# A change to a kernel

A Trainium2 kernel in raw Bass. Each change is traced through the code before it is run; then its result is given, and at the end why.

## The inputs

From the reference program:

~~~python
D_MODEL = 1024
BATCH = 1
SEQ = 256
DEPTH = 2
N_MIXERS = 2
N_ATTN_LAYERS = (DEPTH + 1) // 2
N_SGU_LAYERS = DEPTH // 2
N_HEADS = 16
N_KV_HEADS = 4
HEAD_DIM = 64
Q_PER_KV = N_HEADS // N_KV_HEADS
WINDOW = 128
BLOCK = 128
Q_DIM = N_HEADS * HEAD_DIM
KV_DIM = N_KV_HEADS * HEAD_DIM
QKV_DIM = Q_DIM + 2 * KV_DIM
ALIBI_MAX_BIAS = 8.0
CHUNK = 128
SGU_HALF = 3 * D_MODEL
N_SGU_GROUPS = 8
SGU_GROUP_DIM = SGU_HALF // N_SGU_GROUPS
D_FF = 2816
CONV_WIDTH = 3
EPS = 1e-6
DEPTH_2 = 1
D_SSM = D_MODEL
SSM_HEAD_DIM = 64
SSM_HEADS = D_SSM // SSM_HEAD_DIM
SSM_GROUPS = 2
SSM_STATE = 128
CONV_WIDTH_2 = 5
D_XBC = D_SSM + 2 * SSM_GROUPS * SSM_STATE
ATTN_HEAD_DIM = 64
ATTN_HEADS = D_MODEL // ATTN_HEAD_DIM
ATTN_KV_HEADS = 4
D_ATTN = ATTN_HEADS * ATTN_HEAD_DIM
D_KV = ATTN_KV_HEADS * ATTN_HEAD_DIM
D_MIX = D_SSM + D_ATTN
D_FF_2 = 4 * D_MODEL
IN_SIZES = (D_SSM, D_XBC, 2 * SSM_HEADS, D_ATTN, D_KV, D_KV)
D_IN = sum(IN_SIZES)
_drawn_inputs = setup_inputs
def setup_inputs(seed=0):
    out = dict(first_inputs(seed))
    for name, value in second_inputs(seed + 1).items():
        if name != "x":
            out[name + "_2"] = value
    return out
def setup_inputs(seed=0):
    import zlib
    import numpy as np
    out = dict(_drawn_inputs(seed))
    spreads = {}
    factors = {'sgu_ln_g': 3.365,
     'sgu_ln_b': 8.0,
     'ffn_conv_b': 3.192,
     'conv_b_2': 8.0,
     'd_skip_2': 5.5,
     'ssm_norm_2': 2.898,
     'attn_sink_2': 8.0,
     'norm_mlp_post_2': 3.059}
    for name, (base, spread) in spreads.items():
        noise = np.random.default_rng([zlib.crc32(name.encode()), seed]).standard_normal(out[name].shape)
        drawn = base * np.exp(spread * noise) if base else spread * noise
        out[name] = __import__('jax').numpy.asarray(drawn.astype(out[name].dtype))
    for name, factor in factors.items():
        out[name] = (out[name] * factor).astype(out[name].dtype)
    return out
~~~

## The kernel

This version passes the check below. Parts that the changes do not touch are left out, as marked.

~~~python
import math
from collections import namedtuple
import concourse.bass as bass
import numpy as np
from concourse import mybir
F32 = mybir.dt.float32
F32R = mybir.dt.float32r
ACT = mybir.ActivationFunctionType
ALU = mybir.AluOpType
AX = mybir.AxisListType
P = 128
SEQ = 256
TT = SEQ // P
D = 1024
KT = D // P
EPS = 1e-6
HEADS, KV_HEADS, DH = 16, 4, 64
REP = HEADS // KV_HEADS
QT = HEADS * DH // P
KVT = KV_HEADS * DH // P
QKT = QT + KVT
QK_ORDER = [t for g in range(KVT) for t in (QT + g, *range(REP * g, REP * g + REP))]
SLOPE = [2.0 ** (-8.0 * (h + 1) / HEADS) for h in range(HEADS)]
FT = 2816 // P
SG = 3072
SGT = SG // P
SGC = SG // 512
GROUPS = 8
XT = 1536 // P
MT = 4096 // P
RING = 6
WARM = (4, 4, 5, 3, 2)
UNIT = 1024
N_QKV1 = 0
N_WO1 = N_QKV1 + QT + KVT + 2
N_FFN0 = N_WO1 + KT
N_SGV = N_FFN0 + 3 * FT
N_SGU = N_SGV + 4 * SGC
N_SGO = N_SGU + SGT
N_FFN1 = N_SGO + SGT
N_MIX = N_FFN1 + 3 * FT
N_Z = N_MIX + XT + QT + KVT + 2
N_WO2 = N_Z + KT
N_MLP = N_WO2 + 2 * KT
# ... lines 45 to 50 left out
C_LN = C_XBC + XT * 6
COLS = C_LN + SGT * 2
M_SINK1, M_SINK2, M_BV, M_DTB, M_ALOG, M_SKIP, M_BS, MISC = np.cumsum(
    [0, HEADS, HEADS, KV_HEADS * DH, 2 * HEADS, 2 * HEADS, HEADS, GROUPS * P]).tolist()
# ... lines 55 to 61 stand in the diff
        return nc.alloc_semaphore(name)
    def signals(prefix, names):
        return namedtuple(prefix, names)(*(sem(f"{prefix}_{name}") for name in names.split()))
    raw = sb("raw", [P, RING, UNIT])
    w_hi = sb("w_hi", [P, RING, UNIT], F32R)
    w_lo = sb("w_lo", [P, RING, UNIT], F32R)
# ... lines 68 to 90 left out
    ident, le, gt, ge, lt, one = (tab[:, o:o + P] for o in (T_ID, T_LE, T_GT, T_GE, T_LT, T_ONE))
    ybuf = cut(0, TT, D)
    junk = cut(2048, D)
    raw_loaded = [sem(f"raw_loaded{s}") for s in range(RING)]
    hi_done = sem("hi_done")
    lo_done = sem("lo_done")
    unit_used = sem("unit_used")
    x_loaded, ident_loaded, cols_loaded = sem("x_loaded"), sem("ident_loaded"), sem("cols_loaded")
# ... lines 99 to 104 stand in the diff
        if n >= RING:
            act.wait_ge(unit_used, n - RING + 1 + RING * i)
        act.activation(w_hi[:, s, :], raw[:, s, :], ACT.Copy).then_inc(hi_done, 1)
    def lo_of(dve, n, i=0):
        s = n % RING
        dve.wait_ge(hi_done, n + 1 + RING * i)
        dve.tensor_tensor(w_lo[:, s, :], raw[:, s, :], w_hi[:, s, :].bitcast(F32),
                          ALU.subtract).then_inc(lo_done, 1)
    act_at, dve_at = [0], [0]
    def hi_to(act, n):
        while act_at[0] <= min(n, UNITS - 1):
            hi_of(act, act_at[0])
            act_at[0] += 1
    def lo_to(dve, n):
        while dve_at[0] <= min(n, UNITS - 1):
            lo_of(dve, dve_at[0])
            dve_at[0] += 1
    def three(pe, o, l_hi, l_lo, r_hi, r_lo, first, last):
        pe.matmul(o, l_hi, r_hi, start=first, stop=False)
        pe.matmul(o, l_hi, r_lo, start=False, stop=False)
        return pe.matmul(o, l_lo, r_hi, start=False, stop=last)
    def features(pe, n, o, i=0, pre=None):
        s = n % RING
        pe.wait_ge(lo_done, n + 1 + RING * i)
        for k in range(KT):
            if pre is not None:
                pe.wait_ge(pre.lo, KT * pre.n + k + 1)
            c = slice(k * P, (k + 1) * P)
            mm = three(pe, o, w_hi[:, s, c], w_lo[:, s, c], a_hi[:, k, :], a_lo[:, k, :],
                       k == 0, k == KT - 1)
        mm.then_inc(unit_used, 1)
    def tokens(pe, n, o, k0, nk, width, i=0, pre=None):
        s = n % RING
        pe.wait_ge(lo_done, n + 1 + RING * i)
        for k in range(nk):
            if pre is not None:
                pe.wait_ge(pre.lo, KT * pre.n + k0 + k + 1)
            c = slice(k * width, (k + 1) * width)
            for tt in range(TT):
                t = slice(tt * P, (tt + 1) * P)
                mm = three(pe, o[tt], a_hi[:, k0 + k, t], a_lo[:, k0 + k, t],
                           w_hi[:, s, c], w_lo[:, s, c], k0 + k == 0, k0 + k == KT - 1)
        mm.then_inc(unit_used, 1)
    def accumulate(pe, n, slot, first, last, i=0):
        s = n % RING
        pe.wait_ge(lo_done, n + 1 + RING * i)
        for tt in range(TT):
            t = slice(tt * P, (tt + 1) * P)
            for a, b, f, z in ((a_hi, w_hi, first, False), (a_hi, w_lo, False, False),
                               (a_lo, w_hi, False, last)):
# ... lines 155 to 158 left out
    pre_sems = signals("pre", "sum mean root inv scaled turned hi lo")
    post_sems = signals("post", "sum mean root inv scaled turned hi lo")
    add_sems = signals("update", "biased term added")
    Norm = namedtuple("Norm", "n sum mean root inv scaled turned hi lo")
    Update = namedtuple("Update", "n post pre biased term added")
    def turn_pe(pe, q, base=4):
        for k in range(KT):
            if k % 4 == 0:
                pe.wait_ge(q.scaled, 2 * TT * q.n + TT * (k // 4 + 1))
            for tt in range(TT):
                mm = pe.transpose(turned(k, base)[:, tt * P:(tt + 1) * P], ybuf[:, tt, k * P:(k + 1) * P], ident)
            if k % 2:
                mm.then_inc(q.turned, 1)
    def keep_warm(pe, products, *after):
        pe.wait_ge(*after)
        for _ in range(products):
            pe.matmul(ps[:, 7, 0:P], ident, ident, start=True, stop=True)
    def keep_warm_update(pe, u):
        for tt in range(TT):
            keep_warm(pe, WARM[0], u.post.sum, TT * u.n + tt + 1)
        keep_warm(pe, WARM[1], u.post.inv, u.n + 1)
        for tt in range(TT):
            keep_warm(pe, WARM[2], u.added, TT * u.n + tt + 1)
        for tt in range(TT):
            keep_warm(pe, WARM[3], u.pre.sum, TT * u.pre.n + tt + 1)
    def norm_squares(act, q, view, done, c0):
        for tt in range(TT):
            act.wait_ge(*done(tt))
            if tt:
                act.wait_ge(q.sum, TT * q.n + tt)
            act.activation(junk[:, :], view(tt), ACT.Square,
                           accum_out=st[:, c0 + tt:c0 + tt + 1]).then_inc(q.sum, 1)
    def norm_root(act, q, c0):
        act.wait_ge(q.mean, q.n + 1)
        act.activation(st[:, c0 + 4:c0 + 6], st[:, c0 + 2:c0 + 4], ACT.Sqrt).then_inc(q.root, 1)
    def norm_act(act, q, view, done, c0):
        norm_squares(act, q, view, done, c0)
        norm_root(act, q, c0)
    def norm_mean(dve, q, c0):
        dve.wait_ge(q.sum, TT * (q.n + 1))
        dve.tensor_scalar(st[:, c0 + 2:c0 + 4], st[:, c0:c0 + 2], 1.0 / D, EPS,
                          ALU.mult, ALU.add).then_inc(q.mean, 1)
    def norm_inverse(dve, q, c0):
        dve.wait_ge(q.root, q.n + 1)
        dve.reciprocal(st[:, c0 + 6:c0 + 8], st[:, c0 + 4:c0 + 6]).then_inc(q.inv, 1)
        dve.wait_ge(q.inv, q.n + 1)
    def norm_dve(dve, q, c0):
        norm_mean(dve, q, c0)
        norm_inverse(dve, q, c0)
    def scale_dve(dve, q, c0, src):
        for h in range(2):
            c = slice(h * D // 2, (h + 1) * D // 2)
            for tt in range(TT):
                dve.tensor_scalar(ybuf[:, tt, c], src[:, tt, c], st[:, c0 + 6 + tt:c0 + 7 + tt], None,
                                  ALU.mult).then_inc(q.scaled, 1)
# ... lines 214 to 217 left out
    def halves_act(act, q, g, base=4, tiles=range(KT)):
        for k in tiles:
            act.wait_ge(q.turned, KT // 2 * q.n + k // 2 + 1)
            act.activation(a_hi[:, k, :], turned(k, base), ACT.Copy, scale=gain(g, k)).then_inc(q.hi, 1)
    def halves_dve(dve, q, g, base=4):
        for k in range(KT):
            dve.wait_ge(q.hi, KT * q.n + k // 2 * 2 + 2)
            dve.scalar_tensor_tensor(a_lo[:, k, :], turned(k, base), gain(g, k),
                                     a_hi[:, k, :].bitcast(F32), ALU.mult,
                                     ALU.subtract).then_inc(q.lo, 1)
    def update(n, pre):
        return Update(n, Norm(n, *post_sems), pre, *add_sems)
    acc = [ps[:, 2 * tt:2 * tt + 2, :].rearrange("p a b -> p (a b)") for tt in range(TT)]
    def update_act(act, u, n_last, g, bias, following):
        hi_to(act, n_last + RING - 1)
        act.preload_act_table(ACT.Sqrt)
        if bias:
            norm_act(act, u.post, lambda tt: ybuf[:, tt, :], lambda tt: (u.biased, tt + 1), 0)
        else:
            norm_act(act, u.post, lambda tt: acc[tt],
                     lambda tt: (u.term, TT * u.n + 1) if tt else (unit_used, n_last + 1), 0)
        if g is None:
            return
        norm_act(act, u.pre, lambda tt: x[:, tt, :], lambda tt: (u.added, TT * u.n + tt + 1), 8)
        act.preload_act_table(following)
        halves_act(act, u.pre, g)
    def update_dve(dve, u, n_last, g, r, bias):
        lo_to(dve, n_last + RING - 1)
        dve.wait_ge(row_loaded[r % 2], 16 * (r // 2 + 1))
        dve.wait_ge(unit_used, n_last + 1)
        if bias is not None:
            dve.wait_ge(row_loaded[bias % 2], 16 * (bias // 2 + 1))
            for tt in range(TT):
                dve.tensor_tensor(ybuf[:, tt, :], acc[tt], row[:, bias % 2, :],
                                  ALU.add).then_inc(u.biased, 1)
            for tt in range(TT):
                dve.wait_ge(u.post.sum, TT * u.n + tt + 1)
                dve.tensor_tensor(ybuf[:, tt, :], ybuf[:, tt, :], row[:, r % 2, :],
                                  ALU.mult).then_inc(u.term, 1)
        else:
            for n, tt in enumerate((1, 0)):
                if n:
                    dve.wait_ge(u.post.sum, TT * u.n + 1)
                dve.tensor_tensor(ybuf[:, tt, :], acc[tt], row[:, r % 2, :], ALU.mult).then_inc(u.term, 1)
# ... lines 262 to 267 stand in the diff
        if g is None:
            return
        norm_dve(dve, u.pre, 8)
        scale_dve(dve, u.pre, 8, x)
        halves_dve(dve, u.pre, g)
    F_CV, F_GL, F_PR = cut(3072, 2, SEQ), cut(3584, 2, SEQ), cut(4096, 2, SEQ)
    def ffn_sems(name):
        return signals(name, "copied conv gelu product hi lo")
# ... lines 276 to 279 left out
    def ffn_in_pe(pe, f, n0, t, i=0, first=False):
        b = t % 2
        if not first:
            pe.wait_ge(f.product, t - 1 + 2 * i)
# ... lines 284 to 289 left out
    def ffn_pe(pe, f, n0, pre):
        for n in range(2):
            features(pe, n0 + n, ps[:, n, 0:SEQ], pre=pre)
        ffn_in_pe(pe, f, n0, 1, first=True)
# ... lines 294 to 302 left out
    def ffn_act_step(act, f, n0, t, i, split):
# ... lines 304 to 308 left out
        split(0)
        act.wait_ge(f.conv, 3 * t + 3 + 6 * i)
        if t >= 2:
            act.wait_ge(f.product, t - 1 + 2 * i)
        act.activation(F_GL[:, b, :], F_CV[:, b, :], ACT.Gelu_apprx_tanh).then_inc(f.gelu, 1)
        split(1)
        act.wait_ge(f.product, t + 1 + 2 * i)
# ... lines 316 to 318 left out
        split(2)
    def ffn_dve_step(dve, f, n0, layer, t, i, split):
# ... lines 321 to 332 left out
                                     ALU.mult, ALU.add).then_inc(f.conv, 1)
        split(0)
        split(1)
        dve.wait_ge(f.gelu, t + 1 + 2 * i)
        dve.wait_ge(unit_used, f_g(n0, t) + 2 + RING * i)
        dve.tensor_tensor(F_PR[:, b, :], F_GL[:, b, :], ps[:, f_banks(t, i)[1], 0:SEQ],
                          ALU.mult).then_inc(f.product, 1)
        split(2)
        dve.wait_ge(f.hi, t + 1 + 2 * i)
        dve.tensor_tensor(a_lo[:, KT + b, :], F_PR[:, b, :], a_hi[:, KT + b, :].bitcast(F32),
                          ALU.subtract).then_inc(f.lo, 1)
    def ffn_run(eng, step, half_of, half_to, at, n0):
        half_to(eng, n0 + 5)
        step(0, 0, lambda j: half_to(eng, n0 + 6 + min(j, 1)))
        step(1, 0, lambda j: half_to(eng, n0 + 8 + j))
        with eng.Fori(0, (FT - 2) // 2) as i:
            for t in (2, 3):
                step(t, i, lambda j, t=t: half_of(eng, f_g(n0, t) + 6 + j, i))
        at[0] = n0 + 8 + 3 * (FT - 1)
    def ffn_act(act, f, n0):
        ffn_run(act, lambda t, i, s: ffn_act_step(act, f, n0, t, i, s), hi_of, hi_to, act_at, n0)
    def ffn_dve(dve, f, n0, layer):
        ffn_run(dve, lambda t, i, s: ffn_dve_step(dve, f, n0, layer, t, i, s), lo_of, lo_to, dve_at, n0)
    A_Q, A_K, A_V = cut(3072, QT, SEQ), cut(5120, KVT, SEQ), cut(5632, TT, KV_HEADS * DH)
    def qk_bank(j):
        return 4 + j % 4 if j else 0
    def qk1_pe(pe, j, pre=None):
        if j >= 4:
            pe.wait_ge(at1.qk, j - 3)
        features(pe, N_QKV1 + j, ps[:, qk_bank(j), 0:SEQ], pre=pre)
    def v1_pe(pe):
        pe.wait_ge(at1.qk, QKT - 2)
        for h in range(2):
            tokens(pe, N_QKV1 + QKT + h, [ps[:, 6, 0:256], ps[:, 7, 0:256]], 4 * h, 4, 256)
    def qk1_dve(dve, j):
# ... lines 368 to 370 left out
        dve.tensor_scalar(dst, ps[:, qk_bank(j), 0:SEQ], cols[:, C_BQK + j:C_BQK + j + 1],
                          1.0 if is_k else DH ** -0.5, ALU.add, ALU.mult).then_inc(at1.qk, 1)
    def v1_dve(dve):
        dve.wait_ge(unit_used, N_QKV1 + QKT + 2)
        for tt in range(TT):
            dve.tensor_tensor(A_V[:, tt, :], ps[:, 6 + tt, 0:256], misc[:, M_BV:M_BV + 256],
                              ALU.add).then_inc(at1.v, 1)
    A_S, A_PT = cut(6144, 3, REP, 512), cut(14336, 2, 512)
    def attn_plan(first):
        seen = [[0], [0, 1]] if first else [[0, 1], [0, 1]]
        at, off = [], 0
# ... lines 382 to 385 left out
    def attn_sems(name):
        return signals(name, "qk v scores biased stat exp den norm0 norm1 turned copied out hi lo")
    AttnPe = namedtuple("AttnPe", "scores turn values")
    AttnAct = namedtuple("AttnAct", "exponentials copy high")
    AttnDve = namedtuple("AttnDve", "maxima divide low")
    def attn_pe(pe, q, first):
        seen, at, width = attn_plan(first)
        def scores(g, r):
            half = slice(64 * (g % 2), 64 * (g % 2) + 64)
            if g >= 1:
                pe.wait_ge(q.biased, REP * (g - 1) + r + 1)
            for b in range(TT):
                keys = seen[b]
                mm = pe.matmul(ps[:, r, at[b]:at[b] + P * len(keys)],
                               A_Q[half, REP * (g // 2) + r, b * P:(b + 1) * P],
                               A_K[half, g // 2, keys[0] * P:(keys[-1] + 1) * P],
                               start=True, stop=True)
            mm.then_inc(q.scores, 1)
        def turn(h):
            g, r = h // REP, h % REP
            pe.wait_ge(q.norm0, g + 1)
            pe.wait_ge(q.norm1, g + 1)
            if h >= 2:
                pe.wait_ge(q.copied, h - 1)
            for j in range(width // P):
                mm = pe.transpose(ps[:, 4 + h % 2, j * P:(j + 1) * P],
                                  A_S[:, g % 3, r, j * P:(j + 1) * P], ident)
            mm.then_inc(q.turned, 1)
# ... lines 414 to 427 left out
        return AttnPe(scores, turn, values)
    stq = sb("stq", [P, 2, 7, 2 * REP])
    def attn_act(act, q, first):
        seen, at, width = attn_plan(first)
        def exponentials(g, heads=range(REP)):
            if heads[0] == 0:
                act.wait_ge(q.stat, 5 * g + 5)
                if g >= 2:
                    act.wait_ge(q.den, 2 * g - 3)
                act.activation(stq[:, g % 2, 3, :], stq[:, g % 2, 2, :], ACT.Exp).then_inc(q.exp, 1)
            for r in heads:
                for b in range(TT):
                    s = A_S[:, g % 3, r, at[b]:at[b] + P * len(seen[b])]
                    k = b * REP + r
                    act.activation(s, s, ACT.Exp, bias=stq[:, g % 2, 1, k:k + 1],
                                   accum_out=stq[:, g % 2, 4, k:k + 1]).then_inc(q.exp, 1)
        def copy(h):
            act.wait_ge(q.turned, h + 1)
            act.activation(A_PT[:, h % 2, 0:width], ps[:, 4 + h % 2, 0:width],
                           ACT.Copy).then_inc(q.copied, 1)
# ... lines 448 to 452 left out
        return AttnAct(exponentials, copy, high)
    def attn_normalise(eng, q, first, g, b, done):
        seen, at, width = attn_plan(first)
        s = A_S[:, g % 3, :, at[b]:at[b] + P * len(seen[b])]
# ... lines 457 to 464 stand in the diff
        dist = tab[:, T_D1:T_D1 + width] if first else tab[:, T_D2:T_D2 + width]
        def maxima(g):
            if g >= 3:
                dve.wait_ge(q.turned, REP * (g - 2))
            if g >= 2:
                dve.wait_ge(q.exp, 9 * (g - 1))
            stat = lambda k: stq[:, g % 2, k, :]
            for r in range(REP):
                h = REP * g + r
                dve.wait_ge(q.scores, h + 1)
                dve.scalar_tensor_tensor(A_S[:, g % 3, r, 0:width], dist, -SLOPE[h],
                                         ps[:, r, 0:width], ALU.mult, ALU.add).then_inc(q.biased, 1)
            dve.wait_ge(q.biased, REP * (g + 1))
            for b in range(TT):
                dve.tensor_reduce(stat(0)[:, b * REP:(b + 1) * REP],
                                  A_S[:, g % 3, :, at[b]:at[b] + P * len(seen[b])],
                                  AX.X, ALU.max).then_inc(q.stat, 1)
            dve.wait_ge(q.stat, 5 * g + 2)
            sink = misc[:, m_sink + REP * g:m_sink + REP * (g + 1)]
            both = sink.rearrange("p (a r) -> p a r", a=1).to_broadcast([P, TT, REP])
            two = lambda k: stat(k).rearrange("p (b r) -> p b r", b=TT)
            dve.tensor_tensor(two(0), two(0), both, ALU.max).then_inc(q.stat, 1)
            dve.wait_ge(q.stat, 5 * g + 3)
            dve.tensor_scalar(stat(1), stat(0), -1.0, None, ALU.mult).then_inc(q.stat, 1)
            dve.tensor_tensor(two(2), both, two(0), ALU.subtract).then_inc(q.stat, 1)
        def divide(g):
            stat = lambda k: stq[:, g % 2, k, :]
            dve.wait_ge(q.exp, 9 * (g + 1))
            dve.tensor_tensor(stat(5), stat(4), stat(3), ALU.add).then_inc(q.den, 1)
            dve.wait_ge(q.den, 2 * g + 1)
            if g >= 2:
                dve.wait_ge(q.norm0, g - 1)
                dve.wait_ge(q.norm1, g - 1)
            dve.reciprocal(stat(6), stat(5)).then_inc(q.den, 1)
            attn_normalise(dve, q, first, g, 0, q.norm0)
        def low(g):
            dve.wait_ge(q.hi, g + 1)
            t = KT + 2 * g
            dve.tensor_tensor(a_lo[:, t:t + 2, :].rearrange("p a b -> p (a b)"), ps[:, 6 + g % 2, :],
                              a_hi[:, t:t + 2, :].rearrange("p a b -> p (a b)").bitcast(F32),
                              ALU.subtract).then_inc(q.lo, 1)
        return AttnDve(maxima, divide, low)
# ... lines 507 to 512 stand in the diff
            if j == 5:
                pe.wait_ge(at1.qk, 5)
                for r in range(REP):
                    at.scores(0, r)
            if j == 7:
                for r in range(REP):
                    at.scores(1, r)
            qk1_pe(pe, j, None if j else first)
        v1_pe(pe)
        pe.wait_ge(at1.qk, QKT)
        for r in range(REP):
            at.scores(2, r)
# ... lines 525 to 540 stand in the diff
        hi_to(act, N_QKV1 + 10)
        at.exponentials(0)
        hi_to(act, N_QKV1 + 13)
        at.exponentials(1)
        hi_to(act, N_WO1 + RING - 1)
        for g in range(KV_HEADS):
            for r in range(REP):
                at.copy(REP * g + r)
                if r and g + 2 < KV_HEADS:
                    at.exponentials(g + 2, ([0], [1], [2, 3])[r - 1])
            at.high(g)
    def attn1_dve(dve):
        at = attn_dve(dve, at1, True, M_SINK1)
        for j in range(5):
            lo_to(dve, N_QKV1 + j + 5)
            qk1_dve(dve, j)
        lo_to(dve, N_QKV1 + 10)
        dve.wait_ge(early_loaded, 32)
        at.maxima(0)
        qk1_dve(dve, 5)
        qk1_dve(dve, 6)
        at.maxima(1)
        qk1_dve(dve, 7)
        lo_to(dve, N_QKV1 + 12)
        at.divide(0)
        qk1_dve(dve, 8)
        qk1_dve(dve, 9)
        lo_to(dve, N_QKV1 + 13)
# ... lines 569 to 578 stand in the diff
        at.low(3)
    G_V, G_U = cut(0, TT, SG), cut(TT * SG, SGT, SEQ)
    G_WS, G_R = cut(12288, GROUPS, P), cut(13312, GROUPS, P)
    G_VN, G_AFF, G_PR = cut(14336, 3, TT, P), cut(15104, 3, P), cut(15488, 3, SEQ)
    lns = sb("lns", [P, 40])
    L_SUM, L_SQ, L_TOT, L_NEG, L_VSUM, L_VAR, L_ROOT, L_INV, L_SHIFT = 0, 12, 24, 26, 28, 30, 32, 34, 36
    g_sem = signals("sgu", "v u masked rows rows_out stat square root vn mixed affine gated product hi lo")
    UB = (7, 0, 1)
    VB = (2, 4, 6)
    def sgu_v_pe(pe, c, first=False, pre=None):
        if not first:
            pe.wait_ge(g_sem.v, 2 * (c - 2))
        b = VB[c % 3]
        for k in range(4):
            tokens(pe, N_SGV + 4 * c + k, [ps[:, b, :], ps[:, b + 1, :]], 2 * k, 2, 512, pre=pre)
    def sgu_spatial(pe, j, i=0):
        pe.wait_ge(g_sem.vn, 2 * j + 2 + 12 * i)
        if j >= 3:
            pe.wait_ge(g_sem.gated, j - 2 + 6 * i)
# ... lines 598 to 604 left out
    def sgu_pe(pe, pre):
# ... lines 606 to 609 left out
        for c in range(3):
            sgu_v_pe(pe, c, first=True, pre=None if c else pre)
# ... lines 612 to 641 left out
    def sgu_act(act):
# ... lines 643 to 645 left out
        hi_to(act, N_SGV + 5)
# ... lines 647 to 678 left out
        def high(j, i=0):
            act.wait_ge(g_sem.product, j + 1 + 6 * i)
# ... lines 681 to 717 left out
    def sgu_dve(dve):
# ... lines 719 to 738 left out
        def gate(j, i=0):
# ... lines 740 to 748 left out
            dve.scalar_tensor_tensor(G_PR[:, b, :].rearrange("p (c t) -> p c t", c=TT),
                                     ps[:, 4 + b, 0:SEQ].rearrange("p (c t) -> p c t", c=TT), g,
                                     G_AFF[:, b:b + 1, :].to_broadcast([P, TT, P]), ALU.mult,
                                     ALU.add).then_inc(g_sem.gated, 1)
            dve.wait_ge(g_sem.gated, j + 1 + 6 * i)
            dve.tensor_tensor(G_PR[:, b, :], G_PR[:, b, :], u, ALU.mult).then_inc(g_sem.product, 1)
        def low(j, i=0):
            dve.wait_ge(g_sem.hi, j + 1 + 6 * i)
            dve.tensor_tensor(a_lo[:, KT + j % 3, :], G_PR[:, j % 3, :],
                              a_hi[:, KT + j % 3, :].bitcast(F32), ALU.subtract).then_inc(g_sem.lo, 1)
# ... lines 759 to 781 left out
    def sgu_pool(pool):
        def affine(j):
            b, c, g = j % 3, C_LN + 2 * j + 1, j // 3
            if j >= 3:
                pool.wait_ge(g_sem.gated, j - 2)
# ... lines 787 to 800 left out
    x_sem = signals("xbc", "copied conv silu turned moved")
# ... lines 802 to 807 left out
    def mixer_in_pe(pe, pre, q):
        def turn(j):
            pe.wait_ge(x_sem.silu, j + 1)
            if j >= 2:
                pe.wait_ge(x_sem.moved, j - 1)
            for tt in range(TT):
                mm = pe.transpose(ps[:, 6 + j % 2, tt * P:(tt + 1) * P],
                                  xbc_dst(j)[:, tt * P:(tt + 1) * P], ident)
            mm.then_inc(x_sem.turned, 1)
        for j in range(XT):
            if j >= 2:
                pe.wait_ge(x_sem.copied, j - 1)
            features(pe, x_unit(j), ps[:, x_bank(j), 0:SEQ], pre=None if j else pre)
            if j == 0:
                dt_pe(pe)
            if 1 <= j < XT - 1:
                turn(j - 1)
            if j == DT_SUMS:
                dt_sums_pe(pe)
            if j < QKT:
                if j >= 2:
                    pe.wait_ge(q.qk, j - 1)
                features(pe, x_unit(j) + 1, ps[:, 2 + j % 2, 0:SEQ])
            else:
                if j == QKT:
                    pe.wait_ge(d_sem.decay, 1)
                tokens(pe, x_unit(j) + 1, [ps[:, 0, 0:256], ps[:, 1, 0:256]], 4 * (j - QKT), 4, 256)
    def mixer_in_act(act):
# ... lines 836 to 840 left out
        for j in range(XT):
            hi_to(act, x_unit(j) + 5)
# ... lines 843 to 848 left out
            hi_to(act, x_unit(j) + 6)
# ... lines 850 to 856 left out
            act.activation(xbc_dst(j), S_CV[:, j % 2, :], ACT.Silu).then_inc(x_sem.silu, 1)
    def mixer_in_dve(dve, q):
        for j in range(XT):
            lo_to(dve, x_unit(j) + 5)
# ... lines 861 to 863 left out
            if j >= 2:
                dve.wait_ge(x_sem.silu, j - 1)
# ... lines 866 to 871 left out
            lo_to(dve, x_unit(j) + 6)
            if j == DT_STEP:
                dt_dve(dve)
            if j < QKT:
                dve.wait_ge(unit_used, x_unit(j) + 2)
                dst = A_Q[:, j, :] if j < QT else A_K[:, j - QT, :]
                dve.tensor_scalar(dst, ps[:, 2 + j % 2, 0:SEQ], DH ** -0.5 if j < QT else 1.0, None,
                                  ALU.mult).then_inc(q.qk, 1)
        dve.wait_ge(unit_used, N_Z)
        dve.tensor_copy(A_V[:, :, :], ps[:, 0:2, 0:256]).then_inc(q.v, TT)
    dts = sb("dts", [P, 12, 64])
    ex = sb("ex", [P, 4, HEADS])
    ea = sb("ea", [P, 32])
    d_sem = signals("dt", "w_loaded w_hi w_lo product step exp ln a sums decay")
    V_A, V_NEG, V_E, V_U, V_L, V_D, V_EQ, V_D2, V_RD, V_T, V_DT, V_DA = range(12)
    def dt_pe(pe):
        pe.wait_ge(d_sem.w_lo, 1)
        for tt in range(TT):
            t = slice(tt * P, (tt + 1) * P)
            for k in range(KT):
                mm = three(pe, ps[:, 1, 32 * tt:32 * tt + 32], a_hi[:, k, t], a_lo[:, k, t],
                           wdt_hi[:, k, :], wdt_lo[:, k, :], k == 0, k == KT - 1)
        mm.then_inc(d_sem.product, 1)
    def dt_sums_pe(pe):
        pe.wait_ge(d_sem.step, 12)
# ... lines 897 to 900 left out
        mm.then_inc(d_sem.sums, 1)
    def dt_act(act):
        act.wait_ge(d_sem.step, 2)
        act.activation(dts[:, V_E, :], dts[:, V_NEG, :], ACT.Exp).then_inc(d_sem.exp, 1)
        act.activation(ea[:, :], misc[:, M_ALOG:M_ALOG + 32], ACT.Exp).then_inc(d_sem.exp, 1)
        act.wait_ge(d_sem.step, 3)
        act.activation(dts[:, V_L, :], dts[:, V_U, :], ACT.Ln).then_inc(d_sem.ln, 1)
    def decay_act(act):
        act.wait_ge(d_sem.sums, 1)
        act.activation(ex[:, :, :].rearrange("p a b -> p (a b)"), ps[:, 1, 128:192], ACT.Exp).then_inc(d_sem.decay, 1)
    def dt_dve(dve):
# ... lines 912 to 914 left out
        step = [0]
        def then(ins):
            ins.then_inc(d_sem.step, 1)
            step[0] += 1
            dve.wait_ge(d_sem.step, step[0])
        dve.wait_ge(d_sem.product, 1)
        then(dve.tensor_tensor(two(V_A), ps[:, 1, 0:64].rearrange("p (a b) -> p a b", a=TT), row32(misc, M_DTB), ALU.add))
        then(dve.scalar_tensor_tensor(v(V_NEG), v(V_A), -1.0, v(V_A), ALU.mult, ALU.min))
        dve.wait_ge(d_sem.exp, 2)
# ... lines 924 to 929 left out
        dve.wait_ge(d_sem.ln, 1)
# ... lines 931 to 934 left out
    s_sem = signals("ssd", "la diff exp m pair cb cb_out decayed xdd state state_out off scaled skipped t y comb")
# ... lines 936 to 940 left out
    def y_of(n):
        return ybuf[:, n % 2, (n // 2) * 512:(n // 2 + 1) * 512]
    def x_of(n):
        return S_X[:, n % 2, (n // 2) * 512:(n // 2 + 1) * 512]
    def ssd_pool(pool):
        pool.wait_ge(d_sem.step, 12)
# ... lines 947 to 961 left out
    def ssd_pe(pe):
        def diff(b):
            pe.wait_ge(s_sem.la, b + 1)
            if b >= 2:
                pe.wait_ge(s_sem.exp, b - 1)
# ... lines 967 to 1015 left out
    def ssd_act(act):
        act.wait_ge(x_sem.silu, XT)
        for k in range(4):
            g = k // 2
            for b in range(4 * k, 4 * k + 4):
# ... lines 1021 to 1023 left out
                act.activation(S_E[:, b % 4, :], ps[:, 4 + b % 2, :], ACT.Exp).then_inc(s_sem.exp, 1)
# ... lines 1025 to 1039 left out
    def ssd_dve(dve):
# ... lines 1041 to 1049 left out
        dve.wait_ge(d_sem.decay, 1)
        for k in range(4):
# ... lines 1052 to 1068 left out
            for q in range(2):
                for d in range(2):
                    b = 4 * k + 2 * q + d
                    dve.wait_ge(s_sem.exp, b + 1)
# ... lines 1073 to 1084 left out
    z_sem = signals("z", "silu gated")
    def z_pe(pe, c, k):
        tokens(pe, N_Z + 4 * c + k, [ps[:, 4 + 2 * c, :], ps[:, 5 + 2 * c, :]], 2 * k, 2, 512)
    def z_act(act, c):
        for tt in range(TT):
            act.wait_ge(unit_used, N_Z + 4 * c + 4)
            act.activation(S_Z[:, tt, c * 512:(c + 1) * 512], ps[:, 4 + 2 * c + tt, :],
                           ACT.Silu).then_inc(z_sem.silu, 1)
    def z_dve(dve):
        dve.wait_ge(z_sem.silu, 4)
        for tt in range(TT):
            dve.tensor_tensor(ybuf[:, tt, :], ybuf[:, tt, :], S_Z[:, tt, :], ALU.mult).then_inc(z_sem.gated, 1)
    def wo2(pe, k):
# ... lines 1098 to 1103 stand in the diff
        pe.wait_ge(s_sem.state_out, 4)
        pe.wait_ge(s_sem.cb_out, 8)
        pe.wait_ge(at2.qk, QKT)
        for g in range(3):
            for k in range(2):
                z_pe(pe, g // 2, 2 * (g % 2) + k)
            if g == 0:
                pe.wait_ge(s_sem.comb, 4)
# ... lines 1112 to 1134 stand in the diff
        hi_to(act, N_Z + 7)
# ... lines 1136 to 1168 stand in the diff
        at.maxima(0)
        lo_to(dve, N_Z + 7)
        at.maxima(1)
        at.divide(0)
# ... lines 1173 to 1190 stand in the diff
    def m_up(t):
        return N_MLP + 2 * t - 1 if t else N_MLP
    def m_down(t):
        return N_MLP + 2 * MT - 1 if t == MT - 1 else N_MLP + 2 + 2 * t
# ... lines 1195 to 1198 left out
    def mlp_pe(pe, pre):
        features(pe, m_up(0), ps[:, 0, 0:SEQ], pre=pre)
# ... lines 1201 to 1211 left out
    def mlp_act(act):
        def step(t, i, split):
# ... lines 1214 to 1217 left out
            split(0)
# ... lines 1219 to 1222 left out
            split(1)
        mlp_steps(act, step, hi_of, hi_to, act_at)
    def mlp_dve(dve):
        def step(t, i, split):
# ... lines 1227 to 1229 left out
            split(0)
# ... lines 1231 to 1233 left out
            split(1)
        mlp_steps(dve, step, lo_of, lo_to, dve_at)
    def mlp_steps(eng, step, half_of, half_to, at):
        half_to(eng, N_MLP + 5)
        step(0, 0, lambda j: half_to(eng, N_MLP + 6) if j == 0 else None)
        for t in range(1, 5):
            step(t, 0, lambda j, t=t: half_to(eng, m_up(t) + 6 + j))
        with eng.Fori(0, 8) as i:
            for t in (5, 6, 7):
                step(t, i, lambda j, t=t: half_of(eng, m_up(t) + 6 + j, i))
        at[0] = UNITS - 1
        for t in range(29, MT):
            step(t, 0, lambda j, t=t: half_to(eng, UNITS - 1))
    first, mix = Norm(0, *pre_sems), Norm(5, *pre_sems)
    updates = [update(n, Norm(k, *pre_sems)) for n, k in enumerate((1, 2, 3, 4, 6, 7))]
    ffn = [ffn_sems("ffn0"), ffn_sems("ffn1")]
    at1, at2 = attn_sems("attn1"), attn_sems("attn2")
    x_rows = x_in.rearrange("(t p) d -> p t d", p=P)
    with nc.Block() as block:
        @block.sync
        def _(sp):
            sp.dma_start(x[:], x_rows).then_inc(x_loaded, 16)
            for s in range(RING):
                sp.dma_start(raw[:, s, :], w[s]).then_inc(raw_loaded[s], 16)
            with sp.Fori(0, UNITS // RING - 1) as i:
                for s in range(RING):
                    sp.wait_ge(lo_done, s + 1 + RING * i)
                    sp.dma_start(raw[:, s, :], w[bass.ds(i * RING + RING + s, 1)].rearrange("a p n -> p (a n)")
                                 ).then_inc(raw_loaded[s], 16)
# ... lines 1263 to 1276 stand in the diff
                pool.dma_start(view, src).then_inc(late_loaded, 16)
# ... lines 1278 to 1302 stand in the diff
            act.dma_start(cols[:], cols_in).then_inc(cols_loaded, 16)
            act.preload_act_table(ACT.Sqrt)
            norm_act(act, first, lambda tt: x[:, tt, :], lambda tt: (x_loaded, 16), 8)
            hi_to(act, 1)
            act.wait_ge(cols_loaded, 16)
            halves_act(act, first, 0)
            act.dma_start(tab[:, T_D1:T_D2], tables_in[:, T_D1:T_D2]).then_inc(early_loaded, 16)
            act.dma_start(misc[:, 0:M_BS], misc_in[:, 0:M_BS].to_broadcast([P, M_BS])).then_inc(early_loaded, 16)
            hi_to(act, 5)
            attn1_act(act)
            act.wait_ge(late_loaded, 64)
            act.activation(wdt_hi[:], wdt[:], ACT.Copy).then_inc(d_sem.w_hi, 1)
            hi_to(act, N_FFN0 - 1)
# ... lines 1316 to 1324 left out
            hi_to(act, N_Z + 5)
            ssd_act(act)
            attn2_act(act)
            hi_to(act, N_MLP - 1)
# ... lines 1329 to 1332 left out
        def _(dve):
            norm_dve(dve, first, 8)
            scale_dve(dve, first, 8, x)
            lo_to(dve, 1)
            dve.wait_ge(cols_loaded, 16)
            halves_dve(dve, first, 0)
            attn1_dve(dve)
            dve.wait_ge(d_sem.w_hi, 1)
            dve.tensor_tensor(wdt_lo[:], wdt[:], wdt_hi[:].bitcast(F32), ALU.subtract).then_inc(d_sem.w_lo, 1)
            lo_to(dve, N_FFN0 - 1)
# ... lines 1343 to 1350 left out
            lo_to(dve, N_Z + 5)
            ssd_dve(dve)
            attn2_dve(dve)
            lo_to(dve, N_MLP - 1)
            update_dve(dve, updates[4], N_MLP - 1, 5, 5, None)
            mlp_dve(dve)
            update_dve(dve, updates[5], UNITS - 1, None, 6, None)
        @block.tensor
        def _(pe):
            keep_warm(pe, WARM[4], ident_loaded, 16)
            for tt in range(TT):
                keep_warm(pe, WARM[4], first.sum, tt + 1)
            turn_pe(pe, first)
            attn1_pe(pe)
            keep_warm_update(pe, updates[0])
            turn_pe(pe, updates[0].pre)
            ffn_pe(pe, ffn[0], N_FFN0, updates[0].pre)
            keep_warm_update(pe, updates[1])
            turn_pe(pe, updates[1].pre)
            sgu_pe(pe, updates[1].pre)
            keep_warm_update(pe, updates[2])
            turn_pe(pe, updates[2].pre)
            ffn_pe(pe, ffn[1], N_FFN1, updates[2].pre)
            keep_warm_update(pe, updates[3])
            turn_pe(pe, updates[3].pre)
            mixer_in_pe(pe, updates[3].pre, at2)
# ... lines 1377 to 1379 left out
            turn_pe(pe, updates[4].pre)
            mlp_pe(pe, updates[4].pre)
# ... lines 1382 to 1411 left out
    before = np.where(f > p, p + P - f, FAR)
# ... lines 1413 to 1417 left out
def kernel(**inputs):
# ... lines 1419 to 1425 left out
    build(nc, *(aps[n] for n in ("w", "x", "cols", "misc", "tables", "rows", "ws", "wdt")), out)
    r = run_bass_kernel_spmd(nc, [{"in_" + n: a for n, a in arrays.items()}], core_ids=[0])
    return r.results[0]["out"].reshape(1, SEQ, D)
def layouts(v):
    order = head_order()
    qkv, win2 = v["attn_w_qkv"][0], v["w_in_2"][0]
    z, xbc, dt, q2, k2, v2 = np.split(win2, np.cumsum([D, XT * P, 32, QT * P, 256]), 1)
# ... lines 1433 to 1453 left out
    ln = np.stack([v["sgu_ln_g"][0], v["sgu_ln_b"][0]]).reshape(2, SGT, P).transpose(2, 1, 0).reshape(P, -1)
# ... lines 1455 to 1464 left out
~~~

## The check

Each version is built for the chip and then run in the instruction-level simulator with its race detector on. The run must end, and the outputs must be finite and agree with the reference within bounds. A version can fail by a data race, a semaphore race, a deadlock, NaN or inf, wrong values, a read of memory that it has not written, or a refusal by the build. The simulator fills memory that was never written with NaN and refuses most reads of bytes that still belong to an earlier tile. The race detector takes semaphore waits and drains, with what follows from them, as order. Queue order serves between TensorE's matmuls and transposes, except in the row-tile case below; on another engine it does not order a compute instruction's write after an earlier compute instruction's read, whatever the distance. It also counts as data races, when nothing orders them, two engines on one PSUM bank and 32-partition quadrant, reads included; two matmuls from different row tiles of one tiling mode into one bank and quadrant; and two Pool instructions in which different Q7 cores both read or both write the same 16 partitions, the cores being counted from each operand's start partition. A wait on an engine's compute instruction covers its earlier compute instructions. Most reads of SBUF or PSUM bytes last written under another tensor's name are refused, padding included.

## Change 1, to the kernel above

~~~diff
--- before.py
+++ after.py
@@ -55,7 +55,7 @@
 T_ID, T_LE, T_GT, T_GE, T_LT, T_ONE, T_D1, T_D2, TABLES = np.cumsum(
     [0, P, P, P, P, P, P, 3 * P, 4 * P]).tolist()
 FAR = 1e30
-def build(nc, w, x_in, cols_in, misc_in, tables_in, rows_in, ws_in, wdt_in, out):
+def build(nc, w, x_in, cols_in, misc_in, tables_in, rows_in, ws_in, wdt_in, out, debug=None):
     def sb(name, shape, dt=F32):
         return nc.alloc_sbuf_tensor(name, shape, dt)
     def sem(name):
@@ -99,6 +99,7 @@
     early_loaded, late_loaded, ws_loaded = sem("early_loaded"), sem("late_loaded"), sem("ws_loaded")
     row_loaded = [sem("row_loaded0"), sem("row_loaded1")]
     out_done, pad_ready = sem("out_done"), sem("pad_ready")
+    dumped = sem("dumped")
     def hi_of(act, n, i=0):
         s = n % RING
         act.wait_ge(raw_loaded[s], 16 * (n // RING + 1) + 16 * i)
@@ -262,6 +263,8 @@
         norm_dve(dve, u.post, 0)
         dve.wait_ge(u.term, TT * (u.n + 1))
         for tt in range(TT):
+            if debug is not None and u.n:
+                dve.wait_ge(dumped, 16 * u.n)
             dve.scalar_tensor_tensor(x[:, tt, :], ybuf[:, tt, :], st[:, 6 + tt:7 + tt], x[:, tt, :],
                                      ALU.mult, ALU.add).then_inc(u.added, 1)
         dve.wait_ge(u.added, TT * (u.n + 1))
@@ -457,8 +460,8 @@
         inv = stq[:, g % 2, 6, b * REP:(b + 1) * REP].rearrange("p (r a) -> p r a", a=1)
         eng.wait_ge(q.den, 2 * g + 2)
         eng.tensor_tensor(s, s, inv.to_broadcast([P, REP, P * len(seen[b])]), ALU.mult).then_inc(done, 1)
-    def attn_pool(pool, q, first):
-        for g in range(KV_HEADS):
+    def attn_pool(pool, q, first, batches=range(KV_HEADS)):
+        for g in batches:
             attn_normalise(pool, q, first, g, 1, q.norm1)
     def attn_dve(dve, q, first, m_sink):
         seen, at, width = attn_plan(first)
@@ -507,6 +510,7 @@
     def wo1(pe, k):
         pe.wait_ge(at1.lo, k // 2 + 1)
         accumulate(pe, N_WO1 + k, KT + k, k == 0, k == KT - 1)
+    WO1_FROM = 8
     def attn1_pe(pe):
         at = attn_pe(pe, at1, True)
         for j in range(QKT):
@@ -525,16 +529,17 @@
         pe.wait_ge(at1.v, TT)
         at.turn(0)
         for h in range(HEADS):
-            if h == HEADS - REP - 1:
+            if h == WO1_FROM:
                 pe.wait_ge(at1.biased, HEADS)
-            if h >= HEADS - REP - 1 and h < HEADS - 1:
-                wo1(pe, h - (HEADS - REP - 1))
+            if WO1_FROM <= h < HEADS - 1:
+                wo1(pe, h - WO1_FROM)
             if h + 1 < HEADS:
                 at.turn(h + 1)
+            if h < 2:
+                at.scores(3, 2 * h)
+                at.scores(3, 2 * h + 1)
             at.values(h)
-            if h < REP:
-                at.scores(3, h)
-        for k in range(REP, KT):
+        for k in range(HEADS - 1 - WO1_FROM, KT):
             wo1(pe, k)
     def attn1_act(act):
         at = attn_act(act, at1, True)
@@ -569,10 +574,11 @@
         v1_dve(dve)
         at.maxima(2)
         at.divide(1)
+        lo_to(dve, N_WO1)
+        at.maxima(3)
+        at.divide(2)
+        at.low(0)
         lo_to(dve, N_WO1 + RING - 1)
-        at.maxima(3)
-        at.low(0)
-        at.divide(2)
         at.low(1)
         at.divide(3)
         at.low(2)
@@ -1098,6 +1104,7 @@
         if k >= KT:
             pe.wait_ge(at2.lo, (k - KT) // 2 + 1)
         accumulate(pe, N_WO2 + k, k, k == 0, k == 2 * KT - 1)
+    MIX_TURN, WO2_FROM = 7, 9
     def attn2_pe(pe):
         at = attn_pe(pe, at2, False)
         pe.wait_ge(s_sem.exp, 16)
@@ -1112,23 +1119,26 @@
             for r in range(REP):
                 at.scores(g, r)
         z_pe(pe, 1, 2)
+        pe.wait_ge(z_sem.silu, 2)
+        at.turn(0)
         z_pe(pe, 1, 3)
-        pe.wait_ge(z_sem.silu, 4)
-        at.turn(0)
         for h in range(HEADS):
-            if h == 2 * REP:
+            if h == MIX_TURN:
                 pe.wait_ge(at2.biased, HEADS)
                 turn_pe(pe, mix, 0)
-            if h == HEADS - REP - 1:
+            if h == WO2_FROM:
                 pe.wait_ge(mix.lo, KT * (mix.n + 1))
-            if h >= HEADS - REP - 1 and h < HEADS - 1:
-                wo2(pe, h - (HEADS - REP - 1))
+            if WO2_FROM <= h < HEADS - 1:
+                wo2(pe, h - WO2_FROM)
             if h + 1 < HEADS:
                 at.turn(h + 1)
+            if h < 2:
+                at.scores(3, 2 * h)
+                at.scores(3, 2 * h + 1)
+            if h == 0:
+                pe.wait_ge(z_sem.silu, 4)
             at.values(h)
-            if h < REP:
-                at.scores(3, h)
-        for k in range(REP, 2 * KT):
+        for k in range(HEADS - 1 - WO2_FROM, 2 * KT):
             wo2(pe, k)
     def attn2_act(act):
         at = attn_act(act, at2, False)
@@ -1136,33 +1146,35 @@
         at.exponentials(0)
         z_act(act, 0)
         at.exponentials(1)
+        at.copy(0)
         z_act(act, 1)
-        for h in range(REP):
-            at.copy(h)
-            if h:
-                at.exponentials(2, ([0], [1], [2, 3])[h - 1])
+        at.copy(1)
+        norm_squares(act, mix, lambda tt: ybuf[:, tt, :], lambda tt: (z_sem.gated, tt + 1), 8)
+        norm_root(act, mix, 8)
+        at.copy(2)
+        at.exponentials(2, [0])
+        at.copy(3)
+        at.exponentials(2, [1])
         at.copy(4)
         at.high(0)
-        at.copy(5)
-        norm_squares(act, mix, lambda tt: ybuf[:, tt, :], lambda tt: (z_sem.gated, tt + 1), 8)
-        at.copy(6)
-        at.exponentials(3, [0])
-        at.copy(7)
-        at.exponentials(3, [1, 2, 3])
+        at.exponentials(2, [2, 3])
+        for h in range(5, MIX_TURN + 1):
+            at.copy(h)
+        hi_to(act, N_WO2 + 1)
+        halves_act(act, mix, 6, 0, range(4))
+        at.copy(MIX_TURN + 1)
+        halves_act(act, mix, 6, 0, range(4, KT))
+        at.exponentials(3, [0, 1])
+        at.copy(MIX_TURN + 2)
+        at.exponentials(3, [2, 3])
         at.high(1)
-        norm_root(act, mix, 8)
-        at.copy(8)
-        at.copy(9)
-        halves_act(act, mix, 6, 0, range(4))
-        at.copy(10)
-        halves_act(act, mix, 6, 0, range(4, KT))
-        at.copy(11)
-        hi_to(act, N_WO2 + 1)
+        for h in range(MIX_TURN + 3, HEADS - REP):
+            at.copy(h)
+        hi_to(act, N_WO2 + 4)
         at.high(2)
-        hi_to(act, N_WO2 + 3)
         for h in range(HEADS - REP, HEADS):
             at.copy(h)
-            hi_to(act, N_WO2 + h - (HEADS - REP) + 4)
+            hi_to(act, N_WO2 + h - (HEADS - REP) + 5)
         at.high(3)
     def attn2_dve(dve):
         at = attn_dve(dve, at2, False, M_SINK2)
@@ -1173,18 +1185,18 @@
         at.maxima(2)
         at.divide(1)
         z_dve(dve)
-        at.divide(2)
+        norm_dve(dve, mix, 8)
+        scale_dve(dve, mix, 8, ybuf)
         at.maxima(3)
         at.low(0)
-        norm_mean(dve, mix, 8)
+        at.divide(2)
+        lo_to(dve, N_WO2 + 1)
+        halves_dve(dve, mix, 6, 0)
+        at.divide(3)
         at.low(1)
-        at.divide(3)
-        norm_inverse(dve, mix, 8)
-        scale_dve(dve, mix, 8, ybuf)
-        halves_dve(dve, mix, 6, 0)
-        lo_to(dve, N_WO2 + 1)
+        lo_to(dve, N_WO2 + 4)
         at.low(2)
-        lo_to(dve, N_WO2 + 7)
+        lo_to(dve, N_WO2 + 8)
         at.low(3)
     M_PR, M_RL = cut(3072, 3, SEQ), cut(3840, 3, SEQ)
     m_sem = signals("mlp", "relu square hi lo")
@@ -1263,14 +1275,18 @@
             sp.wait_ge(add_sems.added, 6 * TT)
             sp.dma_start(out.rearrange("(t p) d -> p t d", p=P), x[:]).then_inc(out_done, 16)
             sp.wait_ge(out_done, 16)
+            if debug is not None:
+                sp.wait_ge(dumped, 16 * 5)
         @block.gpsimd
         def _(pool):
             def load_row(r):
                 pool.dma_start(row[:, r % 2, :], rows_in[r:r + 1, :].to_broadcast([P, D])).then_inc(row_loaded[r % 2], 16)
-            def updated(u):
+            def dump(u):
                 pool.wait_ge(add_sems.added, TT * (u + 1))
+                if debug is not None:
+                    pool.dma_start(debug[u].rearrange("(t p) d -> p t d", p=P), x[:]).then_inc(dumped, 16)
             pool.memset(pad[:], 0.0).then_inc(pad_ready, 1)
-            pool.wait_ge(at1.qk, QKT)
+            attn_pool(pool, at1, True, range(2))
             for view, src in ((wdt[:], wdt_in), (tab[:, P:T_D1], tables_in[:, P:T_D1]),
                               (tab[:, T_D2:], tables_in[:, T_D2:]),
                               (misc[:, M_BS:], misc_in[:, M_BS:].to_broadcast([P, MISC - M_BS]))):
@@ -1278,25 +1294,25 @@
             load_row(0)
             load_row(1)
             pool.dma_start(G_WS, ws_in).then_inc(ws_loaded, 16)
-            attn_pool(pool, at1, True)
+            attn_pool(pool, at1, True, range(2, KV_HEADS))
             pool.wait_ge(late_loaded, 64)
             pool.wait_ge(ws_loaded, 16)
             pool.tensor_tensor(G_WS, G_WS, le.rearrange("p (a b) -> p a b", a=1).to_broadcast([P, GROUPS, P]),
                                ALU.mult).then_inc(g_sem.masked, 1)
             pool.wait_ge(updates[0].biased, TT)
             load_row(2)
-            updated(0)
+            dump(0)
             load_row(3)
-            updated(1)
+            dump(1)
             load_row(4)
             sgu_pool(pool)
-            updated(2)
+            dump(2)
             load_row(5)
-            updated(3)
+            dump(3)
             load_row(6)
             ssd_pool(pool)
             attn_pool(pool, at2, False)
-            updated(4)
+            dump(4)
         @block.scalar
         def _(act):
             act.dma_start(ident, tables_in[:, T_ID:T_ID + P]).then_inc(ident_loaded, 16)
~~~

### Trace

1. The hunks, in order.
 - `build` gains `debug=None`.
 - A semaphore `dumped` is allocated.
 - `update_dve` gets a wait on `dumped`, only if `debug is not None`.
 - `attn_pool` gets a `batches` argument.
 - `WO1_FROM = 8`. In `attn1_pe` the wo1 units move from h = 11..14 to h = 8..14. `scores(3, ·)` goes two at a time at h = 0, 1, before `values(h)`. The tail starts at k = 7.
 - `attn1_dve` adds `lo_to(dve, N_WO1)` and orders maxima(3), divide(2), low(0), then `lo_to(N_WO1 + RING - 1)`.
 - `MIX_TURN, WO2_FROM = 7, 9`. `attn2_pe`, `attn2_act` and `attn2_dve` are reordered (banks 0-3, 4/5, 6/7; `mix`, `z_sem`, `at2`).
 - SP gets a debug wait. Pool's `updated` becomes `dump`. `attn_pool(…, range(2))` replaces the wait on `at1.qk` ahead of the late loads, and the remaining batches follow them.

2. Debug parts. The printed call passes ten arguments ending in `out`, so `debug` is None. No wait on `dumped` and no DMA is emitted, and `dump(u)` keeps the old wait on `added`. This part is inert.

3. Pool's new order. Batches 0 and 1 wait for `q.den >= 2` and `>= 4`, given by divide(0) and divide(1) on Vector. Do those need anything from the late loads? `dist` for the first attention is `tab[:, T_D1:…]`, loaded by Scalar under `early_loaded`, and the sinks lie in `misc[:, 0:M_BS]`, loaded there too. `G_WS` starts at 12288, and A_S ends at 6144 + 3·4·512 = 12288, so the early or late `ws` load does not touch A_S. No cycle here.

4. `scores(3, ·)` in attn1. At h = 0, scores(3,0) and scores(3,1) wait `biased >= 9` and `>= 10`; at h = 1, `>= 11` and `>= 12`. These come from maxima(2), which stands before divide(1) on Vector. maxima(2) needs `exp >= 9` and scores 9..12, all issued before turn(0). The waits order the reads of banks 0-3 before the rewrites.

5. maxima(3) now precedes divide(2). It waits `turned >= 4` and `exp >= 18`. turn(1) comes at h = 0, turn(2) at h = 1 (copied >= 1) and turn(3) at h = 2 (copied >= 2), with norm0 and norm1 >= 1 long met. exponentials(1) precedes all copies on Scalar. turn(4) at h = 3 needs norm >= 2, given by divide(1) and Pool batch 1. turn(8) at h = 7 needs norm >= 3: divide(2) needs `exp >= 27`, from exponentials(2) after copy(1), copy(2), copy(3). This chain moves.

6. Weight units. N_WO1 = 8 + 2 + 2 = 12 and N_FFN0 = 20. Before the new line Vector has already run `lo_to(dve, N_QKV1 + 13)`, so `lo_to(dve, 12)` emits nothing. The next call reaches unit 17. `hi_of` for unit 17 waits `unit_used >= 12`, met once v1_pe has ended. So before low(1), `lo_done` can reach 18, and no line of `attn1_dve` raises it further.

7. Now the wo1 placement. `wo1(pe, h - WO1_FROM)` under `WO1_FROM <= h < HEADS - 1` gives, with `pe.wait_ge(at1.lo, k // 2 + 1)`:
 - h = 8, 9: k = 0, 1, lo >= 1. low(0) needs `hi >= 1`, from high(0) after copy(3). Met.
 - h = 10, 11: k = 2, 3, lo >= 2. high(1) follows copy(7), and turn(7) and values(7) were issued by h = 7. Met.
 - h = 12, 13: k = 4, 5, lo >= 3. high(2) follows copy(11). turn(11) was issued at h = 10 and values(11) at h = 11. low(2) stands after divide(3), which needs exp >= 36, and exponentials(3) runs in the g = 1 copies. Met.
 - h = 14: k = 6, lo >= 4. This needs low(3).

8. Can low(3) run while TensorE waits at h = 14? low(3) has `dve.wait_ge(q.hi, g + 1)`, hence hi >= 4. On Scalar, `at.high(3)` comes after `at.copy(15)`, and copy(15) has `act.wait_ge(q.turned, h + 1)`, that is turned >= 16. The sixteenth turn is `at.turn(15)`, issued by `if h + 1 < HEADS: at.turn(h + 1)` at h = 14, which stands below wo1(6) in the same iteration. TensorE's program order puts the wait first, so turned stays at 15. The loop is wo1(6) → lo 4 → low(3) → high(3) → copy(15) → turn(15) → behind wo1(6).

9. Could the left-out body of `high` break it, for instance by incrementing hi more than once? A second, independent condition decides. wo1(6) calls `accumulate` with n = 18, whose `pe.wait_ge(lo_done, n + 1 + RING * i)` needs lo_done >= 19. By step 6 it stops at 18 until `lo_to(dve, N_FFN0 - 1)`, which follows all of attn1_dve and a wait for `d_sem.w_hi >= 1`. Scalar raises w_hi only after `attn1_act`, copy(15) included. Even the high half of unit 18 waits for `hi_to(act, N_FFN0 - 1)`, after copy(15). So this cycle closes from printed lines alone. Before the change the loop reached only k = 3 (lo >= 2, unit 15), clear of both.

10. Attn2, briefly. h = 9..14 gives k = 0..5, all below KT, so `wo2` does not wait on `at2.lo` inside the loop. Unit N_WO2 + 5 needs Scalar's `hi_to` after copy(12) and Vector's `lo_to(N_WO2 + 8)` after low(2), whose inputs are issued by h = 11. turn_pe(mix, 0) at h = 7 waits for `mix.scaled` and biased 16; scale_dve now stands before maxima(3), and the scores for batch 3 are issued at h = 0, 1. No stop shows there, though execution does not get that far.

11. Weighing. No unordered access was found ahead of the stall: the banks 0-3 reuse by wo1(0) at h = 8 is held by `pe.wait_ge(at1.biased, HEADS)`. The stall at h = 14 of attn1 holds on every schedule, by two separate semaphores. The forecast is a deadlock, with TensorE at wo1(6), Scalar at copy(15) and Vector at low(3).

Verdict before the run: it deadlocks (chance of passing: 2 in 100).

### Result

The version deadlocked.

~~~text
DeadlockException: Deadlock detected!
simulate(): machine quiescent with 17 timeline(s) still parked — deadlock:
  core 0 I-151: parked on SemWait { wait: SyncWait { sync_type: semaphore, id: 136, ant_name: Some("update_biased"), wait_mode: sem_ge_imm, wait_value: Some(2), wait_reg: None }, receive_overhead_ns: 8 }
  core 0 I-2140: parked on SemWait { wait: SyncWait { sync_type: semaphore, id: 216, ant_name: Some("attn1_hi"), wait_mode: sem_ge_imm, wait_value: Some(4), wait_reg: None }, receive_overhead_ns: 7 }
  core 0 I-4359: parked on SemWait { wait: SyncWait { sync_type: semaphore, id: 217, ant_name: Some("attn1_lo"), wait_mode: sem_ge_imm, wait_value: Some(4), wait_reg: None }, receive_overhead_ns: 12 }
  core 0 I-460: parked on SemWait { wait: SyncWait { sync_type: semaphore, id: 213, ant_name: Some("attn1_turned"), wait_mode: sem_ge_imm, wait_value: Some(16), wait_reg: None }, receive_overhead_ns: 8 }
[cut]
~~~

## Trying a fix

Steps 8 and 9 found it: `attn1_lo` 4, `attn1_hi` 4 and `attn1_turned` 16 are TensorE, Vector and Scalar; the rest is cut. `WO1_FROM = 8` admits k = 6. The loop must end at k = 5; 9 does that, and the tail follows the constant.

~~~diff
--- before.py
+++ after.py
@@ -511,5 +511,5 @@
         pe.wait_ge(at1.lo, k // 2 + 1)
         accumulate(pe, N_WO1 + k, KT + k, k == 0, k == KT - 1)
-    WO1_FROM = 8
+    WO1_FROM = 9
     def attn1_pe(pe):
         at = attn_pe(pe, at1, True)
~~~

Now h = 9..14 issues k = 0..5 and the tail 6 and 7. At h = 13 and 14 the wait is `lo` >= 3, fed by `copy(11)`, whose turn comes at h = 10; unit 17 needs `lo_done` 18, which is reached. The chief risk is the reordered second attention. There k stays below KT and its waits on `mix`, `z_sem` and units trace clear, though left-out bodies could still hide a race. Chance of passing: 88 in 100.

The patched version passed the check.

The patched version passed, so both loops now run to their ends, the reordered second attention included; it was not run on a chip. The patch cures the fault: the last trip no longer needs `low(3)`. It gives up `wo1(6)` inside the loop, keeping six units there against four before the change. "The loop must end at k = 5" is too strong: an earlier end also breaks the cycle. Nor is all the rest of the message cut: the first printed wait, `update_biased` 2, is Pool's `pool.wait_ge(updates[0].biased, TT)`, which only follows from the stall, since Vector raises that count after `attn1_dve`.

## Why change 1 failed

The rule comes from the code: an engine's program order plus a wait whose producer needs a later instruction of that same engine never clears. Before the change the span from `HEADS - REP - 1` = 11 reached only k = 3, whose wait asks for `lo` >= 2. A chip would hang too (not run); the Trainium skill's page on debugging hangs lists unsatisfiable semaphore waits among the usual causes.

The trace in hindsight. The forecast was right, and step 8 decided it. The "now" in step 5 does not mark a change: in the first attention `maxima(3)` stood before `divide(2)` already, and of the three calls there only `low(0)` moved, to behind `divide(2)`.

Step 9's second block recounts correctly: N_WO1 = 12, so k = 6 is unit 18 and needs `lo_done` >= 19, while `lo_to(dve, N_WO1 + RING - 1)` stops at unit 17, a count of 18. The failing run shows only the first block, since the `at1.lo` wait stands first. In the patched version the loop ends at unit 17, which needs exactly that 18, so neither block remains.

Step 10's reading of attn2 was not tested by the failing run, which stops in attn1. The patched version leaves those lines of the change as they were and passes, which bears the reading out.

To carry over. When steps that wait are moved earlier in one engine's program, check, in a loop for every trip up to the last, that each wait's producer chain does not need an instruction that the same engine issues after that wait; check the weight-unit count as well as the data semaphore.
